# A change to a kernel

A Trainium2 kernel in raw Bass. Each change is traced through the code before it is run; then its result is given, and at the end why.

## The inputs

From the reference program:

~~~python
D_MODEL = 1024
BATCH = 1
SEQ = 512
DEPTH = 2
GRID_W = 64
CTX_LEN = 256
N_MIXERS = 2
RMS_EPS = 1e-6
RW_HEAD = 64
RW_WIDTH = D_MODEL
RW_HEADS = RW_WIDTH // RW_HEAD
W_LORA = 64
A_LORA = 64
RW_IN_COLS = 4 * RW_WIDTH + 2 * (W_LORA + A_LORA)
RW_MIX_COLS = 3 * RW_WIDTH + 2 * (W_LORA + A_LORA)
GN_EPS = 64e-5
DA_HEADS = 8
DA_HEAD = 64
DA_VHEAD = 2 * DA_HEAD
DA_QW = DA_HEADS * 2 * DA_HEAD
DA_VW = DA_HEADS * DA_VHEAD
DA_GW = DA_VW
DA_IN_COLS = 2 * DA_QW + DA_VW + DA_GW
SUBLN_EPS = 1e-5
ROPE_THETA = 10000.0
ROPE_FREQS = DA_HEAD // 4
Q_BLOCK = 128
N_A = (DEPTH + 1) // 2
N_B = DEPTH // 2
HEAD_DIM = 64
N_HEADS_MOBA = 6
N_HEADS_DIL = 6
N_HEADS_MEM = 4
D_MOBA = N_HEADS_MOBA * HEAD_DIM
D_DIL = N_HEADS_DIL * HEAD_DIM
D_MEM = N_HEADS_MEM * HEAD_DIM
D_MIX = D_MOBA + D_DIL + D_MEM
D_IN = 4 * D_MOBA + 4 * D_DIL + 2 * D_MEM
N_MEM = 256
MOBA_BLOCK = 256
MOBA_TOPK = 3
MOBA_Q_CHUNK = 32
DIL_PATTERNS = ((128, 1), (512, 4), (2048, 16))
EPS = 1e-6
def setup_inputs(seed=0):
    out = dict(first_inputs(seed))
    for name, value in second_inputs(seed + 1).items():
        if name != "x":
            out[name + "_2"] = value
    return out
def setup_inputs(seed=0):
    import zlib
    import numpy as np
    out = dict(_drawn_inputs(seed))
    spreads = {}
    factors = {'norm_g': 6.221,
     'rw_w2': 8.0,
     'rw_a0': 7.242,
     'rw_a2': 7.408,
     'rw_gn_g': 45.395,
     'rw_gn_b': 42.481,
     'da_qn': 8.0,
     'da_kn': 8.0,
     'da_lam': 8.0,
     'da_subln': 64.0,
     'mem_2': 2.775,
     'norm_g_2': 8.0,
     'mem_norm_g_2': 25.204,
     'qk_g_2': 8.0}
    for name, (base, spread) in spreads.items():
        noise = np.random.default_rng([zlib.crc32(name.encode()), seed]).standard_normal(out[name].shape)
        drawn = base * np.exp(spread * noise) if base else spread * noise
        out[name] = jnp.asarray(drawn.astype(out[name].dtype))
    for name, factor in factors.items():
        out[name] = (out[name] * factor).astype(out[name].dtype)
    return out
~~~

## The kernel

This version passes the check below. Parts that the changes do not touch are left out, as marked.

~~~python
from collections import Counter, namedtuple
from contextlib import ExitStack
import math
import numpy as np
import concourse.bass as bass
from concourse import mybir
ALU = mybir.AluOpType
ACT = mybir.ActivationFunctionType
F32 = mybir.dt.float32
F32R = mybir.dt.float32r
AX = mybir.AxisListType
NCTX, NLAT, NT = 256, 512, 768
SBUF_BASE, SBUF_BYTES = 16512, 212832
# ... lines 14 to 18 left out
for _name, _w in (("cs", 16), ("ada_b", 48), ("norm_g", 16), ("mu", 26), ("kk", 8), ("ka", 8), ("rk", 8),
                  ("gn_g", 8), ("gn_b", 8), ("a0", 16), ("w0", 16), ("qn", 1), ("kn", 1), ("subln", 1), ("ng2", 16),
# ... lines 21 to 57 left out
        before, upto = (s < q, s <= q) if d == 0 else (s > q, s >= q)
# ... lines 59 to 89 left out
NAMES = (
# ... lines 91 to 104 left out
    "nr_sq nr_mul nr_rq nr_rk nr_sin nr_cos nr_sum tok_t tok_c "
    "sc_mm sm_max sm_neg sm_exp sm_df tr_mm tr_a tr_v pv_mm pv_c pv_sq pv_n at_y yt_hi yt_lo x1_in mem_in out"
# ... lines 107 to 138 left out
        self.psum = ctx.enter_context(nc.psum_tensor("ps", [128, 8, 512], F32))
# ... lines 140 to 175 left out
class Weights:
    def __init__(self, K, c, name, plan):
        self.K, self.plan = K, plan
# ... lines 179 to 197 left out
    def split_hi(self, e, n):
        if n < len(self.plan):
# ... lines 200 to 202 left out
            e.activation(self.hi[:, n % 2], self.raw[:, n % 3], ACT.Copy).then_inc(self.K.s.w_hi, 1)
# ... lines 204 to 208 left out
def product_pe(K, e, W, n, x, cols, banks, free, ready=None):
# ... lines 210 to 234 left out
        for n, a, b, bank in parts:
# ... lines 236 to 247 left out
class Rstd:
    def __init__(self, K, name, times, sums=True):
        self.K = K
# ... lines 251 to 262 left out
    def act(self, e, i, m, r, eps, n):
# ... lines 264 to 268 left out
        e.activation(r, r, ACT.Exp, scale=-0.5).then_inc(self.exp, 1)
# ... lines 270 to 290 left out
class Norm:
    def __init__(self, K, c, name, tag, x, W, streams, A, B, hT, n, own, banks, like=None):
        s = K.s
        self.K, self.x, self.W, self.streams, self.A, self.B, self.hT, self.n, self.own = (
            K, x, W, streams, A, B, hT, n, own)
# ... lines 296 to 336 left out
    def act_root(self, e):
        e.wait_ge(self.ss, self.ss0 + 8)
        for j in range(len(self.cols)):
# ... lines 340 to 343 left out
            e.activation(r, r, ACT.Exp, scale=-0.5).then_inc(self.rs.exp, 1)
# ... lines 345 to 356 left out
    def act_modulate(self, e):
        for k in range(9):
# ... lines 359 to 364 left out
            if k != 1:
                z = max(k - 1, 0)
                e.wait_ge(self.K.s.nx_add, self.add0 + z + 1)
                e.activation(self.hT[0][:, z, 0:self.W], self.x[:, z, :], ACT.Copy).then_inc(self.hi, 1)
    def act_tail(self, e):
        e.wait_ge(self.ss, self.ss0 + 8)
        for j in range(len(self.cols)):
# ... lines 372 to 376 left out
            e.activation(r, r, ACT.Exp, scale=-0.5).then_inc(self.rs.exp, 1)
        for k in range(9):
            if k:
# ... lines 380 to 383 left out
                e.activation(self.hT[0][:, k - 1, 0:self.W], self.place(k - 1), ACT.Copy).then_inc(self.hi, 1)
# ... lines 385 to 390 left out
    def dve_tail(self, e, before=lambda: None):
# ... lines 392 to 416 left out
        self.K, self.layer, self.ring, self.mrow = K, layer, ring, mrow
# ... lines 418 to 439 left out
        K = self.K
# ... lines 441 to 444 left out
        K, AB = self.K, self.K.AB[:, self.layer]
# ... lines 446 to 452 left out
class Early(Modulation):
# ... lines 454 to 468 left out
    def act_row(self, e, c):
# ... lines 470 to 472 left out
        e.activation(self.mrow[:, c % 2, :], self.acc(c), ACT.Copy).then_inc(self.K.s.mod_row, 1)
    def pe_turn(self, e, c):
        K = self.K
# ... lines 476 to 484 left out
class Tiled(Modulation):
# ... lines 486 to 490 left out
    def act_row(self, e, c, src):
        e.wait_ge(self.K.s.mod_mm, self.mm0 + 4 * c + 4)
        e.activation(self.mrow[:, :], src, ACT.Copy).then_inc(self.K.s.mod_row, 1)
# ... lines 494 to 499 left out
class Mix:
    def __init__(self, K, c):
        self.K, T = K, K.T
# ... lines 503 to 534 left out
        K = self.K
# ... lines 536 to 544 left out
    def act_mix(self, e, n, m, mucol, dst, gp=None, bonus=0):
        K, s, i = self.K, self.K.s, m % 2
# ... lines 547 to 549 left out
        def sink(j, a, b):
# ... lines 551 to 553 left out
            elif j == 0:
                e.wait_ge(s.pad_zero, 6)
            o = 1 if a == 0 else 2
            e.activation(pad[:, a + o:b + o], K.psum[:, (2 * n + j) % 4, 0:b - a], ACT.Copy).then_inc(s.evac_a, 1)
# ... lines 558 to 565 left out
        for (a, b), o in zip(self.cols, (0, 1)):
            e.activation(dst[:, a:b], pad[:, a + o + 1:b + o + 1], ACT.Copy,
                         scale=self.omu[:, 0, mucol:mucol + 1]).then_inc(s.mix_own, 1)
    def dve_mix(self, e, n, m, mucol, dst):
        K, s, i = self.K, self.K.s, m % 2
# ... lines 571 to 594 left out
        K, s = self.K, self.K.s
# ... lines 596 to 621 left out
    @staticmethod
# ... lines 623 to 633 left out
        K, s = self.K, self.K.s
# ... lines 635 to 643 left out
        K, s = self.K, self.K.s
# ... lines 645 to 673 left out
        K, s = self.K, self.K.s
# ... lines 675 to 682 left out
    def act_post(self, e, gp):
        K, s, S9 = self.K, self.K.s, self.s9[gp % 2]
# ... lines 685 to 691 left out
        e.activation(S9[:, 7, :], k[:, :], ACT.Copy, scale=kk).then_inc(s.kk_raw, 1)
# ... lines 693 to 700 left out
        for d in range(2):
            e.wait_ge(s.cum_v, 3 * gp + 1 + 2 * d)
            K.exp_ln(e)
            e.activation(self.inverse(d), self.before(d)[0], ACT.Exp, scale=DECAY).then_inc(s.dec_a, 1)
            e.wait_ge(s.dec_a, 4 * gp + 2 * d + 1)
            e.activation(self.er[:, d], self.er[:, d], ACT.Exp, scale=-DECAY).then_inc(s.dec_a, 1)
        yield
        for x, (a, b) in enumerate(self.HALVES):
            for d in range(2):
                e.wait_ge(s.la_mm, 4 * gp + 2 * x + d + 1)
                K.table[0] = "sig"
                e.activation(S9[:, 3 * d, a:b], K.psum[:, 4 + d, 0:b - a], ACT.Sigmoid,
                             bias=K.Q("a0", 8 * d + gp, 1)).then_inc(s.a_sig, 1)
# ... lines 714 to 723 left out
    @staticmethod
# ... lines 725 to 727 left out
        K, s, u = self.K, self.K.s, gp % 2
# ... lines 729 to 734 left out
        K, s, u = self.K, self.K.s, gp % 2
# ... lines 736 to 797 left out
        K, s = self.K, self.K.s
# ... lines 799 to 822 left out
        K, s, u = self.K, self.K.s, gp % 2
# ... lines 824 to 827 left out
        K, s = self.K, self.K.s
# ... lines 829 to 853 left out
    def act_last(self, e):
        K, s, S9 = self.K, self.K.s, self.s9[1]
# ... lines 856 to 861 left out
        e.activation(S9[:, 7, :], k[:, :], ACT.Copy, scale=kk).then_inc(s.kk_raw, 1)
# ... lines 863 to 869 left out
        for d in range(2):
            e.wait_ge(s.cum_v, 22 + 2 * d)
            K.exp_ln(e)
            e.activation(self.inverse(d), self.before(d)[0], ACT.Exp, scale=DECAY).then_inc(s.dec_a, 1)
            e.wait_ge(s.dec_a, 29 + 2 * d)
            e.activation(self.er[:, d], self.er[:, d], ACT.Exp, scale=-DECAY).then_inc(s.dec_a, 1)
            yield
        for x, (a, b) in enumerate(self.HALVES):
            for d in range(2):
                e.wait_ge(s.la_mm, 28 + 2 * x + d + 1)
                K.table[0] = "sig"
                e.activation(S9[:, 3 * d, a:b], K.psum[:, 4 + d, 0:b - a], ACT.Sigmoid,
                             bias=K.Q("a0", 8 * d + 7, 1)).then_inc(s.a_sig, 1)
# ... lines 883 to 890 left out
        K, s, S9, k = self.K, self.K.s, self.s9[1], self.kb[1]
# ... lines 892 to 955 left out
        K, s = self.K, self.K.s
# ... lines 957 to 978 left out
        K = self.K
# ... lines 980 to 990 left out
        K, s = self.K, self.K.s
# ... lines 992 to 1006 left out
        K, s = self.K, self.K.s
# ... lines 1008 to 1033 left out
        K, s = self.K, self.K.s
# ... lines 1035 to 1053 left out
    def pool(self, e, fill):
# ... lines 1055 to 1060 left out
        for i in range(2):
            for cc in (0, 257, 770):
                e.memset(self.pads[i][:, cc:cc + 1], 0.0).then_inc(s.pad_zero, 1)
# ... lines 1064 to 1079 left out
class Scan:
    def __init__(self, K, c, mix):
        self.K = K
# ... lines 1083 to 1100 left out
        self.S = K.sb(c, "S", [2, 4, 64])
# ... lines 1102 to 1114 left out
        self.use, self.pp_use, self.ro_use, self.turn_use = [], {}, {}, {}
        n = Counter()
        for u in range(24):
            if self.turn(u) is not None:
                self.turn_use[u] = len(self.use)
                self.use.append((s.mod_out, self.mod.out0 + self.turn(u) + 1))
            self.pp_use[u] = len(self.use)
            for sem in (s.pp_a, s.pp_a, s.pp_v, s.pp_v):
                n[sem] += 1
                self.use.append((sem, n[sem]))
            for gp in self.read_with(u):
                self.ro_use[gp] = len(self.use)
                n[s.pp_v] += 1
                self.use.append((s.pp_v, n[s.pp_v]))
                self.use.append((s.ra_m, self.rs.done(2 * gp + 1)))
        self.iv = [(s.iv_mm0, s.iv_a0, s.iv_v0), (s.iv_mm1, s.iv_a1, s.iv_v1)]
    @staticmethod
    def turn(u):
        return u // 2 - 2 if u in range(4, 15, 2) else None
    @staticmethod
    def chunks(u):
        return range(2 * u - 4, 2 * u - 2) if 2 <= u < 14 else ()
    @staticmethod
# ... lines 1138 to 1140 left out
    @staticmethod
# ... lines 1142 to 1154 left out
        K, s, w, g, i = self.K, self.K.s, u % 2, u // 6, 6 - 2 * (u % 4)
# ... lines 1156 to 1175 left out
    def free(self, e, i):
        if i:
            e.wait_ge(*self.use[i - 1])
    def pe_prepare(self, e, u):
        K, s, ps, w = self.K, self.K.s, self.K.psum, u % 3
# ... lines 1181 to 1225 left out
    @staticmethod
    def both(d):
        return slice(d, d + 2)
    def act_prepare(self, e, u):
        s, ps, w, i = self.K.s, self.K.psum, u % 3, self.pp_use[u]
        both = ps[:, 0:2, :].rearrange("x k n -> x (k n)")
        if u >= 3:
            e.wait_ge(*self.iv_at(u - 3, mm=16))
        elif u == 2:
            e.wait_ge(s.st_sp, 96)
        e.wait_ge(s.pp_mm, i + 1)
        e.activation(self.BK[w][:, 2:4].rearrange("x n t -> x (n t)"), both, ACT.Copy).then_inc(s.pp_a, 1)
        yield
        e.wait_ge(s.pp_mm, i + 2)
        e.activation(self.vax[w][:].rearrange("x k q j t -> x (k q j t)"), both, ACT.Copy).then_inc(s.pp_a, 1)
# ... lines 1241 to 1250 left out
        s, ps, w, i = self.K.s, self.K.psum, u % 3, self.pp_use[u]
# ... lines 1252 to 1310 left out
    def pe_level(self, e, u, l, b):
        K, ps = self.K, self.K.psum
# ... lines 1313 to 1317 left out
        for d, q in QUADS:
            for c, h in TILES:
# ... lines 1320 to 1322 left out
                elif b == "p":
# ... lines 1324 to 1330 left out
        ps = self.K.psum
# ... lines 1332 to 1346 left out
    def pe_invert(self, e, u):
        K, s, ps, w = self.K, self.K.s, self.K.psum, u % 3
        x, mm = 2 + 2 * (u % 2), self.iv[u % 2][0]
        e.wait_ge(*self.use[self.pp_use[u] + 2])
# ... lines 1351 to 1379 left out
        e.wait_ge(*self.use[self.pp_use[u] + 1])
        e.wait_ge(*self.use[self.pp_use[u] + 3])
# ... lines 1382 to 1409 left out
        for d, c in QUADS:
            for p, j in TILES:
                e.matmul(ps[half(j), 6 + p, self.place(u, d, c)], self.vax[w][half(p), 0, 2 * d + c, j, :],
                         self.V[half(p), c, 0, blk64(2 * d + j)], start=(d, c) == (0, 0), stop=False,
                         skip_group_check=True)
            for p, j in TILES:
                m = e.matmul(ps[half(j), 6 + p, blk64(4 + 2 * d + c)], self.V[half(p), c, 1, blk64(2 * d + j)],
                             self.vax[w][half(p), 0, 2 * d + c, j, :], start=False, stop=False, skip_group_check=True)
        m.then_inc(mm, 1)
        yield
    def act_invert(self, e, u):
        s, ps = self.K.s, self.K.psum
# ... lines 1422 to 1427 left out
        e.activation(self.D1.rearrange("x q j t -> x (q j t)"), ps[:, x, :], ACT.Copy).then_inc(a, 1)
# ... lines 1429 to 1432 left out
        elif u == 1:
            e.wait_ge(s.st_sp, 96)
        for l in range(1, 5):
            e.wait_ge(*self.iv_at(u, mm=2 * l + 2))
            e.activation(self.DE[u % 2][:, 1 - l % 2, :, 0:256], banks[:, :, 0:256], ACT.Copy).then_inc(a, 1)
            yield
            e.wait_ge(*self.iv_at(u, mm=2 * l + 3))
            e.activation(self.DE[u % 2][:, 1 - l % 2, :, 256:512], banks[:, :, 256:512], ACT.Copy).then_inc(a, 1)
# ... lines 1441 to 1447 left out
        e.activation(self.E6[:, :, :], banks[:, :, 0:256], ACT.Copy).then_inc(a, 1)
# ... lines 1449 to 1452 left out
        e.activation(self.Z[:, :, :], banks, ACT.Copy).then_inc(a, 1)
# ... lines 1454 to 1457 left out
    def dve_invert(self, e, u):
        s, ps, w = self.K.s, self.K.psum, u % 3
# ... lines 1460 to 1471 left out
        for l in range(1, 6):
# ... lines 1473 to 1478 left out
            elif l == 1:
# ... lines 1480 to 1508 left out
    def pe_chain(self, e, u):
        s, ps = self.K.s, self.K.psum
        S = self.S
        e.wait_ge(*self.iv_at(u, mm=16))
        e.wait_ge(*self.iv_at(u, v=8))
        for h in range(2):
# ... lines 1515 to 1520 left out
            for d, p in QUADS:
                c = h if d == 0 else 1 - h
                for j in range(2):
                    e.matmul(ps[half(j), 6 + p, blk64(4 + 2 * d + c)], self.QG[half(j), u % 2, c, 1, 2 * p + d, :],
                             S[half(j), sc, 2 * p + d, :], start=False, stop=False, skip_group_check=True)
            for d, p in QUADS:
                c = h if d == 0 else 1 - h
                for j in range(2):
                    m = e.matmul(ps[half(j), 6 + p, self.place(u, d, c)], S[half(j), sc, 2 * p + d, :],
                                 self.QG[half(j), u % 2, c, 0, 2 * p + d, :], start=False, stop=h == 1,
                                 skip_group_check=True)
# ... lines 1532 to 1534 left out
        s, ps, S = self.K.s, self.K.psum, self.S
# ... lines 1536 to 1550 left out
    def dve_output(self, e, u):
# ... lines 1552 to 1555 left out
        if self.first(u, 0):
            if u == 0:
                e.wait_ge(self.mix.st_out[1], 384)
            if u >= 12 and u % 6 == 0:
                e.wait_ge(*self.use[self.ro_use[2 * (u // 6 - 2) + 1]])
# ... lines 1561 to 1570 left out
        K, s = self.K, self.K.s
# ... lines 1572 to 1588 left out
    def act_readout(self, e, gp):
        K, s = self.K, self.K.s
# ... lines 1591 to 1594 left out
        e.wait_ge(*self.use[i])
# ... lines 1596 to 1601 left out
        for j, (a, b) in enumerate(self.cols):
# ... lines 1603 to 1606 left out
            e.activation(rr[:, a:b], rr[:, a:b], ACT.Exp, scale=-0.5).then_inc(self.rs.exp, 1)
        yield
    def dve_readout(self, e, gp):
        K, s = self.K, self.K.s
# ... lines 1611 to 1627 left out
        K, s = self.K, self.K.s
# ... lines 1629 to 1689 left out
        K, s = self.K, self.K.s
# ... lines 1691 to 1721 left out
class Mid:
    def __init__(self, K, c, W, scan):
        self.K, self.W, self.scan, self.mod = K, W, scan, scan.mod
# ... lines 1725 to 1744 left out
        K, s, scan = self.K, self.K.s, self.scan
# ... lines 1746 to 1761 left out
    def pool(self, e):
        K, s = self.K, self.K.s
# ... lines 1764 to 1767 left out
        for k in range(6):
# ... lines 1769 to 1771 left out
            elif k == 3:
# ... lines 1773 to 1792 left out
    def act(self, e):
        K, s, rs = self.K, self.K.s, self.scan.rs
# ... lines 1795 to 1798 left out
        def high(a, b):
            for k in range(a, b):
                e.wait_ge(y_in[k % 4], 16 * (k // 4 + 1))
                e.activation(self.yT[0][:, k, :], self.yr[k % 4][:, :], ACT.Copy).then_inc(s.y_hi, 1)
        high(0, 4)
        for gp, (o, sq, rr, src, bg), bank in self.pairs():
# ... lines 1805 to 1809 left out
        for gp, (o, sq, rr, src, bg), bank in self.pairs():
            for j, (a, b) in enumerate(self.cols):
# ... lines 1812 to 1816 left out
                e.activation(rr[:, a:b], rr[:, a:b], ACT.Exp, scale=-0.5).then_inc(rs.exp, 1)
        for gp, (o, sq, rr, src, bg), bank in self.pairs():
            e.wait_ge(s.ro_v, 3 * gp - 15)
            e.activation(self.yT[0][:, gp, :], o, ACT.Copy).then_inc(s.y_hi, 1)
# ... lines 1821 to 1829 left out
        K, s, rs = self.K, self.K.s, self.scan.rs
        for gp, (o, sq, rr, src, bg), bank in self.pairs():
# ... lines 1832 to 1838 left out
        for gp, (o, sq, rr, src, bg), bank in self.pairs():
            for j, (a, b) in enumerate(self.cols):
                rs.dve_first(e, 2 * gp + j, K.psum[:, bank + j, 0:b - a], sq[:, a:b], rr[:, a:b], 64e-5, 64.0)
        for gp, (o, sq, rr, src, bg), bank in self.pairs():
# ... lines 1843 to 1865 left out
    @staticmethod
    def bank(k, j):
        return 2 + 2 * (k % 3) + j
    def pe_part(self, e, k, q0, q1):
        K, s, W = self.K, self.K.s, self.W
        (hi, lo), wh, wl = self.yT, W.hi[:, k % 2], W.lo[:, k % 2]
        e.wait_ge(s.w_lo, W.lo0 + k + 1)
        for j, (a, b) in enumerate(self.cols):
# ... lines 1874 to 1876 left out
            for q in range(q0, q1):
                if k == 0 and j == 0 and q < 6:
                    e.wait_ge(s.y_lo, q + 1)
                elif k == 0 and j == 0:
# ... lines 1881 to 1887 left out
        K, s = self.K, self.K.s
        e.wait_ge(s.ch_o, 24)
        for gp, (o, sq, rr, src, bg), bank in self.pairs():
# ... lines 1891 to 1895 left out
        for gp, (o, sq, rr, src, bg), bank in self.pairs():
# ... lines 1897 to 1910 left out
class Diff:
    def __init__(self, K, c, W, hT, x2, norm):
        self.K, self.W, self.hT, self.x2, self.norm = K, W, hT, x2, norm
# ... lines 1914 to 1922 left out
        self.st = [K.sb(c, f"st{i}", [8]) for i in range(3)]
        self.aT = two("aT", [6, 512])
# ... lines 1925 to 1927 left out
        self.c0 = {w: K.count(w, n) for w, n in (
            ("nr_sq", 24), ("nr_mul", 8), ("nr_rq", 512), ("nr_rk", 512), ("nr_sin", 16), ("nr_cos", 16), ("nr_sum", 16),
            ("tok_t", 16), ("tok_c", 16), ("sc_mm", 64), ("sm_max", 64), ("sm_neg", 64), ("sm_exp", 64),
            ("sm_df", 128), ("tr_mm", 64), ("tr_a", 32), ("tr_v", 32), ("pv_mm", 8), ("pv_c", 8), ("pv_sq", 8),
            ("pv_n", 8), ("at_y", 8), ("yt_hi", 8), ("yt_lo", 8))}
        self.use = []
        s = K.s
        for h in range(8):
            E = lambda i: (s.evac_a, self.ea0 + 6 * h + i)
            M = lambda i: (s.ra_m, self.ra.done(3 * h + i))
            t = lambda i: (s.tok_c, 2 * h + i)
            self.use += [E(1), E(2), M(0), E(3), E(4), M(1), M(2), E(5), E(6), t(1), t(2)]
        self.cols = {512: [(256, 768)], NT: spans(NT)}
    def take(self, e, i):
        if i >= 3:
            e.wait_ge(*self.use[i - 3])
# ... lines 1944 to 1949 left out
        K, s, psum = self.K, self.K.s, self.K.psum
# ... lines 1951 to 1962 left out
        bank = self.take(e, i + 2)
        for qt in range(4):
# ... lines 1965 to 1993 left out
    def act_project(self, e, h):
        K, s, psum = self.K, self.K.s, self.K.psum
        n, i, b = 8 + 4 * h, 11 * h, h % 2
        ev = self.ea0 + 6 * h
        def evac(out, bank, block, j):
            e.wait_ge(s.prod, self.W.prod(block, j))
            e.activation(out, psum[:, bank, 0:out.shape[-1]], ACT.Copy).then_inc(s.evac_a, 1)
        def square_evac(out, sq, bank, block, j, col):
# ... lines 2002 to 2004 left out
            e.activation(out, m, ACT.Copy, scale=col).then_inc(s.evac_a, 1)
# ... lines 2006 to 2008 left out
        if h >= 2:
            e.wait_ge(s.sc_mm, 8 * (h - 1))
# ... lines 2011 to 2021 left out
        if h >= 2:
            e.wait_ge(s.sm_exp, 8 * (h - 1))
# ... lines 2024 to 2039 left out
        if h >= 2:
            e.wait_ge(s.at_y, h - 1)
        e.wait_ge(s.prod, self.W.prod(n + 3, 0))
        K.table[0] = "silu"
# ... lines 2044 to 2053 left out
    def dve_project(self, e, h):
        K, s, psum = self.K, self.K.s, self.K.psum
# ... lines 2056 to 2083 left out
            self.ra.dve_rest(e, 3 * h + 1 + j, self.sq[1][:, a:c], self.R[1][:, a:c], 64.0)
        yield
        yield
        turned(k[:, 256:768], 1)
        scaled(k, self.R[1], 1, 2)
        yield
        if h >= 2:
            e.wait_ge(s.pv_mm, h - 1)
        for j, (a, c) in enumerate(((0, 4), (4, 6))):
            e.wait_ge(s.tok_t, 2 * h + j + 1)
            e.tensor_copy(self.vb[b][:, a:c, :], psum[:, (i + 9 + j) % 3, 0:128 * (c - a)].rearrange(
                "p (n c) -> p n c", c=128)).then_inc(s.tok_c, 1)
        yield
    def pool_project(self, e, h):
        s, b, n = self.K.s, h % 2, 8 + 4 * h
        q, k, cos = self.qb[b], self.kb[b], self.ac[:, 0:512]
        def turned(buf, z):
            e.wait_ge(*self.exchanged(h, z))
            e.tensor_tensor(buf, buf, cos, ALU.mult).then_inc(s.nr_cos, 1)
        if h:
            self.W.split_lo(e, n + 1)
        yield
        yield
        self.W.split_lo(e, n + 2)
        yield
        yield
        yield
        turned(q[:, :], 0)
        self.W.split_lo(e, n + 3)
        yield
        yield
        yield
        turned(k[:, 256:768], 1)
# ... lines 2117 to 2135 stand in the diff
                e.wait_ge(s.sm_df, 4 * z + 4)
                if qt == 0 and h:
                    e.wait_ge(s.rb_m, self.rb.done(h - 1))
                elif qt:
                    e.wait_ge(s.tr_v, z)
            else:
                e.wait_ge(s.tr_a, z + 1)
            for n in range(n0, n1):
                m = e.transpose(psum[:, 3, 128 * (n - n0):128 * (n - n0) + 128],
                                self.p[0][z % 3][:, 128 * n:128 * n + 128], K.ident)
            m.then_inc(s.tr_mm, 1)
        e.wait_ge(s.nr_mul, h + 1)
        scores(0)
        yield
        if h:
            self.pe_end(e, h - 1)
        scores(1)
        yield
        for qt in range(4):
            if qt:
                turn(qt - 1, 4, 6)
            if qt < 2:
# ... lines 2158 to 2166 stand in the diff
        for n in range(6):
# ... lines 2168 to 2173 stand in the diff
        self.rb.pe(e, h, K.psum[:, 3, :], K.ones, self.sq[2][:, :])
    def act_attend(self, e, h):
        K, s, psum, b = self.K, self.K.s, self.K.psum, h % 2
        def scores(qt):
            z = 4 * h + qt
            st = self.st[z % 3]
            for cc in range(2):
                K.exp_ln(e)
# ... lines 2182 to 2189 stand in the diff
        if h:
            self.act_end(e, h - 1)
        scores(1)
        yield
        for qt in range(4):
            if qt < 2:
                scores(qt + 2)
            yield
            if qt == 0 and h >= 2:
                e.wait_ge(s.pv_mm, h - 1)
            e.wait_ge(s.tr_mm, 2 * (4 * h + qt) + 1)
            e.activation(self.aT[b][:, 0:4, 128 * qt:128 * qt + 128],
                         psum[:, 3, :].rearrange("p (n c) -> p n c", c=128), ACT.Copy).then_inc(s.tr_a, 1)
# ... lines 2203 to 2209 stand in the diff
        e.activation(self.sq[2][:, :], self.x2[:, h, :], ACT.Square).then_inc(s.pv_sq, 1)
        yield
    def act_end(self, e, h):
        self.rb.act(e, h, self.K.psum[:, 3, :], self.R[2][:, :], 1e-5, 128.0)
    def dve_attend(self, e, h):
        K, s, psum, b = self.K, self.K.s, self.K.psum, h % 2
        def scores(qt):
            z = 4 * h + qt
# ... lines 2218 to 2226 stand in the diff
                                ALU.mult, ALU.mult).then_inc(s.sm_neg, 1)
        def differ(qt):
            z = 4 * h + qt
            st, p0, p1 = self.st[z % 3], self.p[0][z % 3], self.p[1][z % 3]
            e.wait_ge(s.sm_exp, 2 * z + 2)
            e.reciprocal(st[:, 4:6], st[:, 2:4]).then_inc(s.sm_df, 1)
            e.wait_ge(s.sm_df, 4 * z + 1)
            e.tensor_scalar(st[:, 5:6], st[:, 5:6], K.sm[:, 67:68], None, ALU.mult).then_inc(s.sm_df, 1)
            e.wait_ge(s.sm_df, 4 * z + 2)
            e.tensor_scalar(p1[:, :], p1[:, :], st[:, 5:6], None, ALU.mult).then_inc(s.sm_df, 1)
            e.wait_ge(s.sm_df, 4 * z + 3)
            e.scalar_tensor_tensor(out=p0[:, :], in0=p0[:, :], scalar=st[:, 4:5], in1=p1[:, :], op0=ALU.mult,
                                   op1=ALU.add).then_inc(s.sm_df, 1)
        def turn(qt):
            z = 4 * h + qt
            e.wait_ge(s.tr_mm, 2 * z + 2)
            e.tensor_copy(self.aT[b][:, 4:6, 128 * qt:128 * qt + 128],
                          psum[:, 3, 0:256].rearrange("p (n c) -> p n c", c=128)).then_inc(s.tr_v, 1)
        scores(0)
        yield
        if h:
            self.dve_sums(e, h - 1)
        scores(1)
        yield
        for qt in range(4):
            if qt == 1 and h >= 2:
                e.wait_ge(s.pv_mm, h - 1)
            differ(qt)
            if qt:
                turn(qt - 1)
            if qt == 0 and h:
                self.dve_end(e, h - 1)
# ... lines 2259 to 2266 left out
    def dve_end(self, e, h):
        K, s = self.K, self.K.s
        self.rb.dve_rest(e, h, self.sq[2][:, :], self.R[2][:, :], 128.0)
        e.wait_ge(s.rb_r, self.rb.done(h))
        e.scalar_tensor_tensor(out=self.x2[:, h, :], in0=self.x2[:, h, :], scalar=K.sm[:, 68:69],
# ... lines 2272 to 2279 left out
    def pool_end(self, e, h):
# ... lines 2281 to 2283 left out
        e.tensor_tensor(self.x2[:, h, :], self.x2[:, h, :], self.gb[h % 2][:, :], ALU.mult).then_inc(s.at_y, 1)
    def act_split(self, e, h):
        s = self.K.s
        e.wait_ge(s.prod, self.W.used(39))
        e.wait_ge(s.at_y, h + 1)
        e.activation(self.hT[0][:, h, 0:512], self.x2[:, h, :], ACT.Copy).then_inc(s.yt_hi, 1)
    def pool_split(self, e, h):
        s = self.K.s
        e.wait_ge(s.yt_hi, h + 1)
        e.tensor_tensor(self.hT[1][:, h, 0:512], self.x2[:, h, :], self.hT[0][:, h, 0:512].bitcast(F32),
# ... lines 2294 to 2306 left out
        K, s = self.K, self.K.s
# ... lines 2308 to 2315 left out
        K, s = self.K, self.K.s
        self.together(lambda h: self.pe_project(e, h), lambda h: self.pe_attend(e, h), lambda h: self.pe_end(e, h),
                      lambda h: None)
    def act(self, e):
        K, s = self.K, self.K.s
        e.wait_ge(s.lam_v, 4)
        K.exp_ln(e)
        e.activation(K.sm[:, 64:66], K.sm[:, 64:66], ACT.Exp).then_inc(s.lam_e, 1)
        self.together(lambda h: self.act_project(e, h), lambda h: self.act_attend(e, h), lambda h: self.act_end(e, h),
                      lambda h: self.act_split(e, h))
    def dve(self, e):
        K, s = self.K, self.K.s
        sm, lv = K.sm, K.Q("lam")
        for i in range(2):
# ... lines 2330 to 2334 left out
            e.reduce_sum(sm[:, 64 + i:65 + i], sm[:, 0:64], AX.X).then_inc(s.lam_v, 1)
# ... lines 2336 to 2350 left out
class Second:
    def __init__(self, K, c, W, x2, diff):
        self.K, self.W, self.x2, self.diff = K, W, x2, diff
# ... lines 2354 to 2358 left out
        with ExitStack() as cl:
            self.mem = [K.sb(cl, "mem0", [8, 256], at=diff.end), K.sb(cl, "mem1", [8, 256])]
            for l in range(2):
                A = lambda k, s, l=l: K.Q("ng2", 8 * l + k, 1)
                Am = lambda k, s, l=l: K.Q("mng2", 8 * l + k, 1)
                self.nx.append(Norm(K, cl, "nx", "n", x2, 512, [(0, 512, 0)], A, None, self.hT, 3, False, (6,),
# ... lines 2365 to 2368 left out
        self.aT = [K.sb(c, f"aTc{i}", [4, 512]) for i in range(3)]
# ... lines 2370 to 2376 left out
        self.st = [K.sb(c, f"stc{i}", [8]) for i in range(4)]
# ... lines 2378 to 2380 left out
        self.c0 = {w: K.count(w, n) for w, n in (
            ("nr_sq", 32), ("nr_mul", self.scaled(16)), ("nr_rq", 768), ("nr_rk", 768), ("nr_sin", 24), ("nr_cos", 24), ("nr_sum", 24),
            ("tok_t", 16), ("tok_c", 16), ("sc_mm", 128), ("sm_max", 128), ("sm_neg", 128), ("sm_exp", 128),
            ("sm_df", 256), ("tr_mm", 128), ("tr_a", 64), ("tr_v", 64), ("pv_mm", 16), ("at_y", 16), ("yt_hi", 16),
            ("yt_lo", 16))}
        self.use, self.use0 = [], []
        s = K.s
        for P in range(16):
            self.use0.append(len(self.use))
            E = lambda i: (s.evac_a, self.ea0 + 4 * P + i)
            M = lambda i: (s.ra_m, self.ra.done(2 * P + i))
            self.use += [E(1), E(2), M(0), E(3), M(1), E(4), (s.tok_c, self.c0["tok_c"] + P + 1)]
    @staticmethod
    def kind(P):
        return min(P % 8 // 3, 2)
    @staticmethod
    def turned(P):
        return 12 * (P // 8) + 2 * min(P % 8, 6)
    @staticmethod
# ... lines 2400 to 2403 left out
    def take(self, e, i):
        if i >= 3:
            e.wait_ge(*self.use[i - 3])
# ... lines 2407 to 2409 left out
    def wide(self, P):
        return 512 if self.kind(P) < 2 else 256
    def pe_project(self, e, P):
        K, s, psum, o = self.K, self.K.s, self.K.psum, self.c0
        n, i, b, w, t = self.block(P), self.use0[P], P % 2, self.wide(P), self.kind(P) < 2
# ... lines 2415 to 2428 left out
        bank = self.take(e, i + 2)
        if self.kind(P) == 1:
# ... lines 2431 to 2451 left out
        bank = self.take(e, i + 6)
# ... lines 2453 to 2457 left out
    def roots(self, P):
        if self.kind(P) == 1:
            return self.sq[0][:, :], self.R[0][:, :], 512
        return self.mq[:, :], self.rq[P % 2][:, :], 8
    def act_project(self, e, P):
        K, s, psum, o = self.K, self.K.s, self.K.psum, self.c0
        n, i, b, w, t = self.block(P), self.use0[P], P % 2, self.wide(P), self.kind(P) < 2
        def evac(out, use, z):
            e.wait_ge(s.prod, self.W.prod(n + z, 0))
            e.activation(out, psum[:, use % 3, 0:out.shape[-1]], ACT.Copy).then_inc(s.evac_a, 1)
        def square_evac(out, sq, use, z):
            if P and (z or self.kind(P - 1) == 1):
                e.wait_ge(s.nr_mul, o["nr_mul"] + (self.scaled(P) if z else self.scaled(P - 1) + 1))
            elif P:
                e.wait_ge(self.ra.ss, self.ra.ss0 + 2 * P - 1)
            e.wait_ge(s.prod, self.W.prod(n + z, 0))
            m = psum[:, use % 3, 0:out.shape[-1]]
            e.activation(sq, m, ACT.Square).then_inc(s.nr_sq, 1)
            g = 6 * (P // 8) + 2 * self.kind(P) + z
            e.activation(out, m, ACT.Copy, scale=K.sm[:, 72 + g:73 + g] if z and self.kind(P) != 1 else
# ... lines 2478 to 2481 left out
        if P >= 2:
            e.wait_ge(s.sc_mm, o["sc_mm"] + 8 * (P - 1))
            e.wait_ge(s.at_y, o["at_y"] + P - 1)
# ... lines 2485 to 2488 left out
        if P >= 2:
            e.wait_ge(s.sm_exp, o["sm_exp"] + 8 * (P - 1))
# ... lines 2491 to 2504 left out
        K.table[0] = "silu"
# ... lines 2506 to 2516 left out
    def dve_project(self, e, P):
        K, s, psum, o = self.K, self.K.s, self.K.psum, self.c0
        i, b, w, t = self.use0[P], P % 2, self.wide(P), self.kind(P) < 2
        q, k, sin = self.qb[b], self.kb[b], self.bc[:, 512:1024]
        def rstd(z, use):
# ... lines 2522 to 2524 left out
            self.ra.dve_first(e, 2 * P + z, psum[:, use % 3, 0:wr], M, r, 1e-6, 64.0)
# ... lines 2526 to 2529 left out
        def scaled(buf, z):
# ... lines 2531 to 2535 left out
            if z == 0 and self.kind(P) != 1:
# ... lines 2537 to 2556 left out
        if P >= 2:
            e.wait_ge(s.pv_mm, o["pv_mm"] + P - 1)
        e.wait_ge(s.tok_t, o["tok_t"] + P + 1)
        e.tensor_copy(self.vb[b][:, 0:w // 128, :], psum[:, (i + 6) % 3, 0:w].rearrange(
            "p (n c) -> p n c", c=128)).then_inc(s.tok_c, 1)
        yield
    def pool_project(self, e, P):
        s, o, b, w, t, n = self.K.s, self.c0, P % 2, self.wide(P), self.kind(P) < 2, self.block(P)
        q, k, cos = self.qb[b], self.kb[b], self.bc[:, 0:512]
        def turned(buf, z):
            e.wait_ge(*self.exchanged(P, z))
            e.tensor_tensor(buf, buf, cos, ALU.mult).then_inc(s.nr_cos, 1)
        if P % 8:
            self.W.split_lo(e, n + 1)
        yield
        yield
        self.W.split_lo(e, n + 2)
        yield
        yield
        self.W.split_lo(e, n + 3)
        yield
        if t:
            turned(q[:, :], 0)
        yield
        self.W.split_lo(e, n + 4)
        yield
        if t:
            turned(k[:, :], 1)
        yield
    def steps(self, scores, scale, finish):
        scores(0)
        yield
        for z in range(8):
            scale(z)
            if z % 2 == 0 and z < 6:
                scores(z + 2)
            if z:
                finish(z - 1)
            yield
        finish(7)
# ... lines 2597 to 2612 stand in the diff
            e.wait_ge(s.sm_df, o["sm_df"] + 2 * i + 2)
            if i >= 2:
                e.wait_ge(s.tr_a if i % 2 else s.tr_v, o["tr_a" if i % 2 else "tr_v"] + i // 2)
            for y in range(n // 128):
# ... lines 2617 to 2623 stand in the diff
            if P:
                e.wait_ge(s.at_y, o["at_y"] + P)
            nk = 4 if t else 2
            for y in range(nk):
                q0 = 128 * y if t else 0
                for j in range(2):
                    m = e.matmul(psum[64 * j:64 * j + 64, 6, q0:512], v[:, y, 64 * j:64 * j + 64],
                                 self.aT[(2 * P + j) % 3][:, y, q0:512], start=y == 0, stop=y == nk - 1,
                                 skip_group_check=True)
            m.then_inc(s.pv_mm, 1)
        e.wait_ge(s.nr_mul, o["nr_mul"] + self.scaled(P + 1))
        yield from self.steps(scores, lambda z: None, finish)
        values()
    def act_attend(self, e, P):
        K, s, psum, o, b = self.K, self.K.s, self.K.psum, self.c0, P % 2
        def exponent(z):
            i, n = 8 * P + z, self.keys(P, z)
            st, pp = self.st[i % 4], self.pr[i % 4]
            K.exp_ln(e)
# ... lines 2643 to 2649 stand in the diff
            if j:
                e.wait_ge(s.tr_mm, o["tr_mm"] + i + 1)
                if P:
                    e.wait_ge(s.pv_mm, o["pv_mm"] + P)
                e.activation(self.aT[(2 * P + j) % 3][:, 0:n // 128, 128 * qt:128 * qt + 128],
                             psum[:, 7, 0:n].rearrange("p (n c) -> p n c", c=128), ACT.Copy).then_inc(s.tr_a, 1)
        yield from self.steps(lambda z: (exponent(z), exponent(z + 1)), lambda z: None, finish)
        e.wait_ge(s.at_y, o["at_y"] + P + 1)
        if P >= 8:
            e.wait_ge(s.prod, self.W.used(87))
        e.activation(self.yT[0][:, P % 8, :], self.yo[:, :], ACT.Copy).then_inc(s.yt_hi, 1)
    def dve_attend(self, e, P):
        K, s, psum, o = self.K, self.K.s, self.K.psum, self.c0
        kind = self.kind(P)
        def maximum(z):
            i, qt, n = 8 * P + z, z // 2, self.keys(P, z)
            st, pp = self.st[i % 4], self.pr[i % 4]
            if i >= 4:
                e.wait_ge(s.tr_mm, o["tr_mm"] + i - 3)
            e.wait_ge(s.sc_mm, o["sc_mm"] + i + 1)
            if kind < 2:
                w0 = (1024 if kind == 0 else 1536) + 384 - 128 * qt
                e.tensor_tensor_reduce(out=pp[:, 0:n], in0=psum[:, 4 + i % 2, 0:n], in1=self.bc[:, w0:w0 + n],
# ... lines 2673 to 2679 stand in the diff
            else:
                e.wait_ge(s.ra_r, self.ra.done(2 * P))
                e.tensor_scalar(st[:, 1:2], st[:, 0:1], self.rq[P % 2][:, z:z + 1], -1.0, ALU.mult,
                                ALU.mult).then_inc(s.sm_neg, 1)
        def scale(z):
            i, n = 8 * P + z, self.keys(P, z)
            st, pp = self.st[i % 4], self.pr[i % 4]
            e.wait_ge(s.sm_exp, o["sm_exp"] + i + 1)
            e.reciprocal(st[:, 3:4], st[:, 2:3]).then_inc(s.sm_df, 1)
            e.wait_ge(s.sm_df, o["sm_df"] + 2 * i + 1)
            e.tensor_scalar(pp[:, 0:n], pp[:, 0:n], st[:, 3:4], None, ALU.mult).then_inc(s.sm_df, 1)
        def finish(z):
            i, (qt, j), n = 8 * P + z, divmod(z, 2), self.keys(P, z)
            if j == 0:
                e.wait_ge(s.tr_mm, o["tr_mm"] + i + 1)
                if P >= 2:
                    e.wait_ge(s.pv_mm, o["pv_mm"] + P - 1)
                e.tensor_copy(self.aT[(2 * P + j) % 3][:, 0:n // 128, 128 * qt:128 * qt + 128],
                              psum[:, 3, 0:n].rearrange("p (n c) -> p n c", c=128)).then_inc(s.tr_v, 1)
        yield from self.steps(lambda z: (maximum(z), maximum(z + 1)), scale, finish)
        e.wait_ge(s.pv_mm, o["pv_mm"] + P + 1)
        e.wait_ge(s.evac_a, self.ea0 + 4 * P + 4)
        if P:
            e.wait_ge(s.yt_lo, o["yt_lo"] + P)
        e.tensor_tensor(self.yo[:, :], psum[:, 6, :], self.gb[P % 2][:, :], ALU.mult).then_inc(s.at_y, 1)
    def pool_attend(self, e, P):
        s, o = self.K.s, self.c0
        for _ in range(10):
            yield
        e.wait_ge(s.yt_hi, o["yt_hi"] + P + 1)
        e.tensor_tensor(self.yT[1][:, P % 8, :], self.yo[:, :], self.yT[0][:, P % 8, :].bitcast(F32),
                        ALU.subtract).then_inc(s.yt_lo, 1)
    def together(self, l, project, attend):
        run(project(8 * l))
        for P in range(8 * l, 8 * l + 7):
# ... lines 2715 to 2720 left out
    def pe_out(self, e, l):
        K, s = self.K, self.K.s
        y, lo0, ev = self.from_y(l)
        e.wait_ge(s.tok_c, self.c0["tok_c"] + 8 * l + 8)
# ... lines 2725 to 2757 left out
    def dve_out(self, e, l):
        K, s = self.K, self.K.s
# ... lines 2760 to 2765 left out
        for k in range(8):
            e.wait_ge(s.prod, self.W.prod(80 + 40 * l + k, 0))
            if l < 0:
                e.scalar_tensor_tensor(out=self.x2[:, k, :], in0=K.psum[:, k % 2, :], scalar=K.modc[:, 1, 16 + k, 0:1],
                                       in1=self.x2[:, k, :], op0=ALU.mult, op1=ALU.add).then_inc(s.evac_v, 1)
            else:
                e.tensor_tensor(self.x2[:, k, :], K.psum[:, k % 2, :], self.x2[:, k, :],
# ... lines 2773 to 2789 left out
    def sp(self, e):
        K, s = self.K, self.K.s
        e.wait_ge(s.yt_lo, self.diff.c0["yt_lo"] + 8)
        e.dma_start(self.x2[:, :, :], K.T["x1"][:, :, 256:768]).then_inc(s.x1_in, 16)
# ... lines 2794 to 2802 left out
        for k in range(8):
            e.wait_ge(s.evac_v, self.ev0 + 9 + k)
            e.dma_start(K.T["out"][:, k, :], self.x2[:, k, :]).then_inc(s.out, 16)
# ... lines 2806 to 2833 left out
def build(nc, T):
    with ExitStack() as ctx:
        K = Place(nc, ctx, T)
# ... lines 2837 to 2844 left out
        for l in range(2):
            for pi in range(8):
                kind = min(pi // 3, 2)
                if kind < 2:
                    plan += [(T["w_in2"][l, 12 * kind + pi - 3 * kind + 3 * z], 1) for z in range(4)]
# ... lines 2850 to 2855 left out
        x2 = K.sb(ctx, "x2", [8, 512], at=SBUF_BYTES - 16384)
# ... lines 2857 to 2860 left out
        with ExitStack() as c:
            diff = Diff(K, c, W, hT, x2, mid.norm)
            assert K.top <= low - 2 * 24576
        second = Second(K, ctx, W, x2, diff)
# ... lines 2865 to 2910 left out
def kernel(**inputs):
# ... lines 2912 to 2915 left out
    I = {k: _np.asarray(v) for k, v in inputs.items()}
# ... lines 2917 to 2940 left out
    put("a0", _np.concatenate([cols(I["rw_a0"][0, d]) for d in range(2)], axis=1))
# ... lines 2942 to 2968 left out
    for k, a in arrays.items():
        a = _np.ascontiguousarray(a)
        feed["in_" + k] = a
        T[k] = nc.dram_tensor("in_" + k, a.shape, _mybir.dt.float32, kind="ExternalInput").ap()
    for k, shape in (("str", (8, 6, 128, 9, 128)), ("bg", (8, 128, 2, 768)),
                     ("y", (128, 8, 768))):
        T[k] = nc.dram_tensor("s_" + k + "_dram", shape, _mybir.dt.float32, kind="Internal").ap()
    T["x1"] = nc.dram_tensor("x1s", (128, 8, 768), _mybir.dt.float32, kind="Internal").ap()
    T["out"] = nc.dram_tensor("out_x", (128, 8, 512), _mybir.dt.float32, kind="ExternalOutput").ap()
# ... lines 2978 to 2981 left out
~~~

## The check

Each version is built for the chip and then run in the instruction-level simulator with its race detector on. The run must end, and the outputs must be finite and agree with the reference within bounds. A version can fail by a data race, a semaphore race, a deadlock, NaN or inf, wrong values, a read of memory that it has not written, or a refusal by the build. The simulator fills memory that was never written with NaN and refuses most reads of bytes that still belong to an earlier tile.

## Change 1, to the kernel above

~~~diff
--- before.py
+++ after.py
@@ -2117,19 +2117,45 @@
         self.W.split_lo(e, n + 4)
         yield
         yield
+    def scored(self, h, qt, cc):
+        if self.spare(h, qt):
+            return self.K.psum[:, 0:3, :].rearrange("p a n -> p (a n)")[:, 768 * cc:768 * cc + 768]
+        return self.K.psum[:, 4 + 2 * cc:6 + 2 * cc, :].rearrange("p a n -> p (a n)")[:, 0:768]
+    @staticmethod
+    def spare(h, qt):
+        return h == 7 and qt % 2 == 1
     def pe_attend(self, e, h):
         K, s, psum, b = self.K, self.K.s, self.K.psum, h % 2
         q, k, v = self.qb[b], self.kb[b], self.vb[b]
         def scores(qt):
             z = 4 * h + qt
+            if self.spare(h, qt) and qt == 1:
+                for use in self.use[-3:]:
+                    e.wait_ge(*use)
             for cc in range(2):
-                if z:
+                if h == 7 and qt >= 2:
+                    e.wait_ge(s.sm_exp, 2 * z - 3 + cc)
+                elif z and not self.spare(h, qt):
                     e.wait_ge(s.sm_exp, 2 * z - 1 + cc)
-                for a0, a1 in ((0, 512), (512, 768)):
-                    m = e.matmul(psum[:, 4 + 2 * cc + a0 // 512, 0:a1 - a0],
-                                 q[64 * cc:64 * cc + 64, 128 * qt:128 * qt + 128], k[64 * cc:64 * cc + 64, a0:a1],
-                                 start=True, stop=True)
+                out = self.scored(h, qt, cc)
+                for a0, a1 in ((256, 768), (0, 256)) if self.spare(h, qt) and cc else ((0, 512), (512, 768)):
+                    if self.spare(h, qt) and cc and a0 == 0:
+                        e.wait_ge(s.sc_mm, 2 * z + 1)
+                    m = e.matmul(out[:, a0:a1], q[64 * cc:64 * cc + 64, 128 * qt:128 * qt + 128],
+                                 k[64 * cc:64 * cc + 64, a0:a1], start=True, stop=True)
                 m.then_inc(s.sc_mm, 1)
+        def values(qt):
+            z = 4 * h + qt
+            e.wait_ge(s.tr_a, z + 1)
+            e.wait_ge(s.tr_v, z + 1)
+            e.wait_ge(s.tok_c, 2 * h + 2)
+            if qt == 0:
+                e.wait_ge(s.sm_exp, 2 * z + 2)
+            out = self.last_values()[:, qt // 2, 128 * (qt % 2):128 * (qt % 2) + 128]
+            for n in range(6):
+                m = e.matmul(out, v[:, n, :], self.aT[b][:, n, 128 * qt:128 * qt + 128], start=n == 0, stop=n == 5)
+            if qt == 3:
+                m.then_inc(s.pv_mm, 1)
         def turn(qt, n0, n1):
             z = 4 * h + qt
             if n0 == 0:
@@ -2158,9 +2184,15 @@
                 scores(qt + 2)
             yield
             turn(qt, 0, 4)
+            if h == 7 and qt:
+                values(qt - 1)
             yield
         turn(3, 4, 6)
         yield
+        if h == 7:
+            values(3)
+            yield
+            return
         e.wait_ge(s.tr_a, 4 * h + 4)
         e.wait_ge(s.tr_v, 4 * h + 4)
         e.wait_ge(s.tok_c, 2 * h + 2)
@@ -2168,6 +2200,8 @@
             m = e.matmul(psum[:, 3, :], v[:, n, :], self.aT[b][:, n, :], start=n == 0, stop=n == 5)
         m.then_inc(s.pv_mm, 1)
         yield
+    def last_values(self):
+        return self.K.psum[:, 5:8:2, 256:512]
     def pe_end(self, e, h):
         K, s = self.K, self.K.s
         e.wait_ge(s.pv_sq, h + 1)
@@ -2182,8 +2216,7 @@
                 if z >= 3:
                     e.wait_ge(s.tr_mm, 2 * (z - 2))
                 e.wait_ge(s.sm_neg, 2 * z + cc + 1)
-                e.activation(self.p[cc][z % 3][:, :],
-                             psum[:, 4 + 2 * cc:6 + 2 * cc, :].rearrange("p a n -> p (a n)")[:, 0:768], ACT.Exp,
+                e.activation(self.p[cc][z % 3][:, :], self.scored(h, qt, cc), ACT.Exp,
                              scale=self.rq[b][:, 2 * qt + cc:2 * qt + cc + 1], bias=st[:, cc:cc + 1], accum_out=st[:, 2 + cc:3 + cc]).then_inc(s.sm_exp, 1)
         scores(0)
         yield
@@ -2203,7 +2236,11 @@
             yield
         yield
         e.wait_ge(s.pv_mm, h + 1)
-        e.activation(self.x2[:, h, :], psum[:, 3, :], ACT.Copy).then_inc(s.pv_c, 1)
+        if h == 7:
+            e.activation(self.x2[:, h, :].rearrange("p (a n) -> p a n", a=2), self.last_values(),
+                         ACT.Copy).then_inc(s.pv_c, 1)
+        else:
+            e.activation(self.x2[:, h, :], psum[:, 3, :], ACT.Copy).then_inc(s.pv_c, 1)
         e.wait_ge(s.pv_c, h + 1)
         if h:
             e.wait_ge(s.pv_n, h)
@@ -2218,9 +2255,7 @@
             st = self.st[z % 3]
             for cc in range(2):
                 e.wait_ge(s.sc_mm, 2 * z + cc + 1)
-                e.reduce_max(st[:, cc:cc + 1],
-                             psum[:, 4 + 2 * cc:6 + 2 * cc, :].rearrange("p a n -> p (a n)")[:, 0:768],
-                             AX.X).then_inc(s.sm_max, 1)
+                e.reduce_max(st[:, cc:cc + 1], self.scored(h, qt, cc), AX.X).then_inc(s.sm_max, 1)
                 e.wait_ge(s.sm_max, 2 * z + cc + 1)
                 e.wait_ge(s.ra_r, self.ra.done(3 * h))
                 e.tensor_scalar(st[:, cc:cc + 1], st[:, cc:cc + 1], self.rq[b][:, 2 * qt + cc:2 * qt + cc + 1], -1.0,
@@ -2597,16 +2632,24 @@
         yield
     def keys(self, P, z):
         return 128 * (z // 2 + 1) if self.kind(P) < 2 else 256
+    @staticmethod
+    def score_bank(P, z):
+        return (0 if P % 8 == 7 and z // 2 % 2 else 4) + z % 2
     def pe_attend(self, e, P):
         K, s, psum, o, b = self.K, self.K.s, self.K.psum, self.c0, P % 2
         q, k, v, t = self.qb[b], self.kb[b], self.vb[b], self.kind(P) < 2
         def scores(z):
             i, qt, n = 8 * P + z, z // 2, self.keys(P, z)
-            if i:
+            if P % 8 == 7 and z == 2:
+                for use in self.use[self.use0[P] + 4:self.use0[P] + 7]:
+                    e.wait_ge(*use)
+            elif P % 8 == 7 and z:
+                e.wait_ge(s.sm_exp, o["sm_exp"] + i - 2)
+            elif i:
                 taken = s.sm_max if self.kind((i - 1) // 8) < 2 else s.sm_exp
                 e.wait_ge(taken, o["sm_exp"] + i)
             for j in range(2):
-                e.matmul(psum[:, 4 + j, 0:n], q[64 * j:64 * j + 64, 128 * qt:128 * qt + 128],
+                e.matmul(psum[:, self.score_bank(P, z + j), 0:n], q[64 * j:64 * j + 64, 128 * qt:128 * qt + 128],
                          k[64 * j:64 * j + 64, 0:n], start=True, stop=True).then_inc(s.sc_mm, 1)
         def finish(z):
             i, n = 8 * P + z, self.keys(P, z)
@@ -2617,7 +2660,25 @@
                 m = e.transpose(psum[:, 7 if i % 2 else 3, 128 * y:128 * y + 128],
                                 self.pr[i % 4][:, 128 * y:128 * y + 128], K.ident)
             m.then_inc(s.tr_mm, 1)
+            if P % 8 == 7 and z % 2 and z > 1:
+                last_values(z // 2 - 1)
+        def last_values(qt):
+            e.wait_ge(s.tr_a, o["tr_a"] + 4 * P + qt + 1)
+            e.wait_ge(s.tr_v, o["tr_v"] + 4 * P + qt + 1)
+            if qt == 0:
+                e.wait_ge(s.tok_c, o["tok_c"] + P + 1)
+                e.wait_ge(s.at_y, o["at_y"] + P)
+            for y in range(2):
+                for j in range(2):
+                    m = e.matmul(psum[64 * j:64 * j + 64, 6, 128 * qt:128 * qt + 128], v[:, y, 64 * j:64 * j + 64],
+                                 self.aT[(2 * P + j) % 3][:, y, 128 * qt:128 * qt + 128], start=y == 0, stop=y == 1,
+                                 skip_group_check=True)
+            if qt == 3:
+                m.then_inc(s.pv_mm, 1)
         def values():
+            if P % 8 == 7:
+                last_values(3)
+                return
             e.wait_ge(s.tr_a, o["tr_a"] + 4 * P + 4)
             e.wait_ge(s.tr_v, o["tr_v"] + 4 * P + 4)
             e.wait_ge(s.tok_c, o["tok_c"] + P + 1)
@@ -2643,7 +2704,7 @@
             e.wait_ge(s.sm_neg, o["sm_neg"] + i + 1)
             if i >= 4:
                 e.wait_ge(s.tr_mm, o["tr_mm"] + i - 3)
-            e.activation(pp[:, 0:n], pp[:, 0:n] if self.kind(P) < 2 else psum[:, 4 + i % 2, 0:n], ACT.Exp,
+            e.activation(pp[:, 0:n], pp[:, 0:n] if self.kind(P) < 2 else psum[:, self.score_bank(P, z), 0:n], ACT.Exp,
                          scale=0.125 if self.kind(P) == 1 else self.rq[b][:, z:z + 1], bias=st[:, 1:2], accum_out=st[:, 2:3]).then_inc(s.sm_exp, 1)
         def finish(z):
             i, (qt, j), n = 8 * P + z, divmod(z, 2), self.keys(P, z)
@@ -2673,7 +2734,7 @@
                                        scale=1.0, scalar=-3.0e38, op0=ALU.add, op1=ALU.max,
                                        accum_out=st[:, 0:1]).then_inc(s.sm_max, 1)
             else:
-                e.reduce_max(st[:, 0:1], psum[:, 4 + i % 2, 0:n], AX.X).then_inc(s.sm_max, 1)
+                e.reduce_max(st[:, 0:1], psum[:, self.score_bank(P, z), 0:n], AX.X).then_inc(s.sm_max, 1)
             e.wait_ge(s.sm_max, o["sm_max"] + i + 1)
             if kind == 1:
                 e.tensor_scalar(st[:, 1:2], st[:, 0:1], -0.125, None, ALU.mult).then_inc(s.sm_neg, 1)
~~~

### Trace

1. Hunks, in order.
- Diff `scored`/`spare`: for h=7, qt 1 and 3, scores go to banks 0–2 flattened (cc0 columns 0:768, cc1 768:1536); otherwise banks 4–5 and 6–7.
- Diff `pe_attend.scores`: new waits on `use[-3:]`, `sm_exp`, `sc_mm`; split order for spare cc1.
- `values(qt)`, `last_values`: head 7's PV per query tile into banks 5 and 7, columns 256:512; waits `tr_a`, `tr_v`, `tok_c`, `sm_exp`.
- Main loop: `values(qt-1)` after `turn(qt,0,4)`; `values(3)` and return.
- ACT Exp and DVE `reduce_max` read `scored`; ACT copies `last_values()` into `x2[:,7]`.
- Second `score_bank`: P%8=7, z=2,3,6,7 use banks 0,1; new waits; `last_values(qt)` into bank 6; ACT and DVE reads follow `score_bank`.

2. Geometry of spare scores. cc0: 0:512 is bank 0, 512:768 is bank 1 columns 0:256. cc1 starts at 768: `(256,768)` is flat 1024:1536, all of bank 2; `(0,256)` is flat 768:1024, bank 1 columns 256:512. Each matmul stays in one bank. cc0 uses rows 0:64, cc1 rows 64:128: two row tiles writing bank 1. `e.wait_ge(s.sc_mm, 2 * z + 1)` before the `a0 == 0` matmul waits for cc0's last matmul to complete, so the two TensorE writes are separated.

3. Numbers for h=7: z=28..31. `sc_mm` and `sm_exp` reach 2z+cc+1 for (z,cc). Scores waits on `sm_exp`: z=28: 55, 56 (z=27's Exps, banks 4–7). z=29: none, only `use[-3:]` = E(6), `tok_c` 15, 16 of head 7, uses 85, 86, 87, banks 1, 2, 0: the last users of each projection bank. z=30: 57, 58 (z=28's Exps). z=31: 59, 60 (z=29's Exps); cc0 overwrites bank 1 columns 0:256 after 59 only, while z=29's cc1 Exp may still read bank 1 columns 256:512.

4. Is bank 1 written while another engine reads it? Take z=29. PE issues cc0's two matmuls, the second increments `sc_mm` to 59. DVE: `e.wait_ge(s.sc_mm, 2 * z + cc + 1)` is 59 for cc0, then `e.reduce_max(st[:, cc:cc + 1], self.scored(h, qt, cc), AX.X)` reads bank 0 and bank 1 columns 0:256. PE: `e.wait_ge(s.sc_mm, 2 * z + 1)` is also 59, then the matmul writes bank 1 columns 256:512 on all 128 partitions. Both are released by the same increment. PE waits on no `sm_max` or `sm_exp` of z=29 here; DVE cc0 does not wait for 60. The Trainium skill, "PSUM — Partial Sum Buffer", states that two engines on one bank × quadrant at once collide even at disjoint columns, with wrong reads and a `PSUM_COLLISION` error. Nothing orders this TensorE write against the VectorE read of bank 1.

5. Further pairs on bank 1. ACT's Exp of cc0 waits `sm_neg` 59, which follows only `sc_mm` 59, so it too is unordered with the PE write of columns 256:512. DVE's cc1 `reduce_max` (after `sc_mm` 60) reads bank 1 columns 256:512 while ACT's cc0 Exp reads columns 0:256: DVE does not wait for `sm_exp` 59, and the same page counts read against read. Step 3's z=31 case adds a PE write against z=29's cc1 Exp. The same pattern repeats at z=31. In the old layout each cc owned two banks, so none of these pairs existed.

6. `values` against banks 5 and 7. PE order: scores(0), `pe_end(6)`, scores(1), scores(2), turn(0,0,4), turn(0,4,6), scores(3), turn(1,0,4), values(0). values(0) writes bank 5 columns 256:384 and waits `sm_exp` 2·28+2=58. Scores z=30 cc0 sits in bank 4 and bank 5 columns 0:256; its Exp raises `sm_exp` to 61. Is 61 implied? turn(1,0,4) waits `sm_df` 4·29+4=120; DVE's differ(1) implies `sm_exp` 60 only. `tr_a` 29: ACT's order is scores(0), scores(1), scores(2), then the aT copy that raises `tr_a` to 29, so that copy comes after z=30's Exps in ScalarE's FIFO queue, though without a wait on them. The copy itself needs `tr_mm` 57. Queue order is the link here; the Exps of z=30 are issued first and ACT also waits `tr_mm` before the copy. This is a weaker suspicion than step 4.

7. Accumulation bits. values(qt) opens with `start=n == 0` and runs six matmuls back to back. values(1)'s start clears bank 5's bits but not values(0)'s finished data. No group is interrupted; values(0),(1) land in bank 5, (2),(3) in bank 7, matching `x2` rearranged with a=2 as columns 0:256, 256:512. z=30's cc1 data in bank 7 columns 0:256 is consumed long before values(2), which follows turn(3,0,4) and `sm_df` 128, implying `sm_exp` 64. `pv_mm` still gains one increment for h=7, value 8; ACT's read waits for it.

8. Deadlock in Diff? scores(1) waits `tok_c` 16, raised in `dve_project(7)`; `together` is left out, but head 7's projection is paired with head 6's attention, and `Second.together` runs `project` first in that manner. values(0) waits `tr_v` 29, from DVE `turn(0)` after differ(1), needing `tr_mm` 58, issued earlier by PE. values(2) needs `tr_v` 31, `tr_mm` 62, issued before turn(3,0,4). No cycle in the printed lines.

9. Second, P=7: i=56+z, kind 2, n=256. scores(0): banks 4,5, waits `sm_exp` o+56. scores(2): banks 0,1, waits E(4) region uses +4,+5,+6, three consecutive uses, so all of banks 0–2. scores(4): banks 4,5, waits o+58, the Exps of z=0,1. scores(6): banks 0,1, waits o+60, the Exps of z=2,3. Each j has a bank of its own; Exp follows the DVE max through `sm_neg`. These close.

10. Second `last_values`. finish(3) calls qt 0, finish(5) qt 1, finish(7) qt 2, `values` qt 3. `tr_a` o+4P+qt+1 is the copy for z=2qt+1, `tr_v` for z=2qt; both transposes precede on PE. Bank 6's previous reader is covered by `at_y` o+P. j=0 and j=1 write partitions 0:64 and 64:128, different quadrants, so each start clears only its own; groups complete before the next qt. DVE reads bank 6 after `pv_mm` o+P+1. Banks 0,1 reuse by `pe_out` is in left-out lines; its PE work follows `last_values(3)`, which implies all Exps.

11. Weighing. Shapes, counts and accumulation hold; no deadlock shows. The fault met first is step 4: at h=7, qt=1, the PE write of bank 1 columns 256:512 and the DVE read of bank 1 columns 0:256 start from the same `sc_mm` value with no order between them, on every schedule; step 5 adds more such pairs. The bytes are disjoint, so the outcome depends on the detector judging by bank; the Trainium skill does not say how it does. The forecast is a PSUM bank conflict, reported as a data race.

Verdict before the run: it fails with a data race (chance of passing: 30 in 100).

### Result

The version failed with a data race.

~~~text
PsumBankConflict: PSUM bank conflict (core 0): DVE READ(ps) and the earlier PE WRITE(ps) both use PSUM bank 1, partitions 0-31, and nothing orders them: the earlier instruction is PE instruction #12797 and engine DVE is only synchronized with PE instructions through #12795.
Prior Instruction I-25177 :  PE Matmult wait:S[sc_mm]>=59 out=[dt.float32@ps_set+768:[[4096, 128], [1, 256]]] in=[dt.float32@kb1_139_set+49152:[[768, 64], [1, 256]], dt.float32@qb1_137_set+32896:[[512, 64], [1, 128]]] start_tensor_calc=True stop_tensor_calc=True tile_size=(64, 128) tile_position=(64, 0)  update:S[sc_mm]++1
Current Instruction I-8723 : DVE TensorReduce wait:S[sc_mm]>=59 out=[dt.float32@st2_163_set:[[8, 128], [1, 1]]] in=[dt.float32@ps_set:[[4096, 128], [1, 768]]] op=AluOpType.max axis=AxisListType.X  update:S[sm_max]++1
~~~

## Trying a fix

Steps 4 and 5 found this: #12797 is z=29's cc1 matmul into columns 256:512 of bank 1, released by sc_mm 59 together with cc0's reduce_max. PE must instead await cc0's Exp, sm_exp 2z+1; the reuse at z=31 needs both Exps of z=29, sm_exp 60.

~~~diff
--- before.py
+++ after.py
@@ -2135,5 +2135,5 @@
             for cc in range(2):
                 if h == 7 and qt >= 2:
-                    e.wait_ge(s.sm_exp, 2 * z - 3 + cc)
+                    e.wait_ge(s.sm_exp, 2 * z - 2 if self.spare(h, qt) else 2 * z - 3 + cc)
                 elif z and not self.spare(h, qt):
                     e.wait_ge(s.sm_exp, 2 * z - 1 + cc)
@@ -2141,5 +2141,5 @@
                 for a0, a1 in ((256, 768), (0, 256)) if self.spare(h, qt) and cc else ((0, 512), (512, 768)):
                     if self.spare(h, qt) and cc and a0 == 0:
-                        e.wait_ge(s.sc_mm, 2 * z + 1)
+                        e.wait_ge(s.sm_exp, 2 * z + 1)
                     m = e.matmul(out[:, a0:a1], q[64 * cc:64 * cc + 64, 128 * qt:128 * qt + 128],
                                  k[64 * cc:64 * cc + 64, a0:a1], start=True, stop=True)
~~~

The cc0 Exp follows its maximum through sm_neg, so both reads of bank 1 precede the cc1 write, and sc_mm 60 or 64 then orders the cc1 reads. Both Exps of z=29 precede z=31. The new PE waits need only transposes already issued, so no printed line closes a cycle. The remaining risks are the queue-order link of values(0) in step 6 and left-out users of banks 5 and 7. Chance of passing: 85 in 100.

The patched version passed the check.

The run confirms that the wait on cc0's Exp cures the fault; the patched version was not run on a chip. It gives up overlap of the upper-half write with cc0's maximum and Exp. "the reuse at z=31 needs both Exps of z=29, sm_exp 60" is false: `tr_a` 29 in turn(0,4,6) already orders them, so that edit is redundant. "need only transposes" omits `sc_mm` and `sm_neg`. The queue-order link of values(0) is not a remaining risk of the patched version: scores(3) now waits for `sm_exp` 63 before values(0) is issued, and that count includes both Exps of z=30. The order in which DVE issues its scores(2) and scores(3) stands in left-out lines, so the absence of a cycle rests on the run.

## Why change 1 failed

The rule that decides is that a conflict is judged per bank and 32 partitions, not per byte, and that release by the same semaphore value gives two engines no order between them. The Trainium skill, "PSUM — Partial Sum Buffer", agrees, giving status 1004, so a chip would be harmed when the two accesses overlap (not run). In the original kernel each cc owned two banks, and its Exp was awaited before they were reused.

The trace in hindsight. The forecast before the first run was right, and step 4 decided it. One clause is false: step 3's claim, repeated in step 5, that at z=31 cc0's write of bank 1 may meet z=29's cc1 Exp. The PE reaches scores(3) only after turn(0,4,6), whose `e.wait_ge(s.tr_a, z + 1)` waits for 29, and the copy that raises `tr_a` to 29 stands behind the Exps of z=29 and z=30 in ScalarE's FIFO queue. The first result settles step 11's doubt: the detector judges by bank. The pairs of step 5 were not reached in that run; the patched version orders them. Step 6's suspicion was not tested: the first run stopped earlier, and in the patched version the wait for `sm_exp` 63 in scores(3) orders z=30's Exps before values(0). Step 8 rested on the left-out `together`, and step 10's close on left-out `pe_out` lines. The patch does not touch the `Second` changes of steps 9 and 10.

To carry over. When a change packs two PSUM regions into a shared bank, list every engine access to that bank in each group of 32 partitions, reads included, and check that a chain of waits and queue order separates each cross-engine pair; disjoint columns do not separate them, and release by the same semaphore value gives no order.
